# A change to a kernel

A Trainium2 kernel in raw Bass. Each change is traced through the code before it is run; then its result is given, and at the end why.

## The inputs

From the reference program:

~~~python
D_MODEL = 1024
BATCH = 1
SEQ = 512
DEPTH = 4
DEC_BATCH = 8
DEC_SEQ = 1
PAST_LEN = 1024
PAGE_SIZE = 128
N_MIXERS = 3
N_NSA = (DEPTH + 2) // 3
N_GDN = (DEPTH + 1) // 3
N_LRU = DEPTH // 3
NSA_DH = 64
NSA_HEADS = D_MODEL // NSA_DH
NSA_HPG = 4
NSA_KV = NSA_HEADS // NSA_HPG
NSA_Q = NSA_HEADS * NSA_DH
NSA_KVW = NSA_KV * NSA_DH
NSA_IN = NSA_Q + 6 * NSA_KVW + 3 * NSA_HEADS
ROT_DIM = NSA_DH // 4
ROPE_THETA = 500000.0
L_CMP = 32
L_SEL = 64
N_SEL = 16
WINDOW = 512
Q_BLOCK = 128
GDN_DK = 128
GDN_DV = 128
GDN_HEADS = D_MODEL // GDN_DV
GDN_QK = GDN_HEADS * GDN_DK
GDN_VW = GDN_HEADS * GDN_DV
GDN_CONV = 4
GDN_CONV_CH = 2 * GDN_QK + GDN_VW
GDN_IN = GDN_CONV_CH + GDN_VW + 2 * GDN_HEADS
GDN_CHUNK = 64
D_RNN = D_MODEL
LRU_BLOCKS = 8
LRU_BW = D_RNN // LRU_BLOCKS
LRU_CONV = 4
LRU_C = 8.0
D_FF = ((8 * D_MODEL // 3 + 127) // 128) * 128
FFN_CONV = 3
EPS = 1e-6
NEG = -1e30
FORCE = 1e4
kernel_name = 'nsa_gdn_rglru_hybrid_step'
~~~

The reference program's inputs, by name, type and shape:

~~~text
x_prompt: float32 [1, 512, 1024]
x_sample: float32 [8, 1, 1024]
cache_nsa_cmp: float32 [2, 80, 128, 2, 4, 64]
cache_nsa_sel: float32 [2, 80, 128, 2, 4, 64]
state_nsa_win: float32 [2, 8, 512, 2, 4, 64]
state_gdn_S: float32 [1, 8, 8, 128, 128]
state_gdn_conv: float32 [1, 8, 3, 3072]
state_lru_h: float32 [1, 8, 1024]
state_lru_conv: float32 [1, 8, 3, 1024]
state_ffn_conv: float32 [4, 8, 2, 5632]
page_table: int32 [8, 8]
norm_mix_g: float32 [4, 1024]
norm_ffn_g: float32 [4, 1024]
norm_final_g: float32 [1024]
nsa_w_in: float32 [2, 1024, 2608]
nsa_cmp_pe: float32 [2, 2, 32, 64]
nsa_cmp_w: float32 [2, 2, 32, 64, 64]
nsa_w_out: float32 [2, 1024, 1024]
gdn_w_in: float32 [1, 1024, 4112]
gdn_conv_w: float32 [1, 4, 3072]
gdn_A_log: float32 [1, 8]
gdn_dt_bias: float32 [1, 8]
gdn_norm_g: float32 [1, 128]
gdn_w_out: float32 [1, 1024, 1024]
lru_w_in: float32 [1, 1024, 2048]
lru_conv_w: float32 [1, 4, 1024]
lru_conv_b: float32 [1, 1024]
lru_w_ga: float32 [1, 8, 128, 128]
lru_b_ga: float32 [1, 1024]
lru_w_gx: float32 [1, 8, 128, 128]
lru_b_gx: float32 [1, 1024]
lru_lambda: float32 [1, 1024]
lru_w_out: float32 [1, 1024, 1024]
ffn_w_in: float32 [4, 1024, 5632]
ffn_conv_w: float32 [4, 3, 5632]
ffn_w_out: float32 [4, 2816, 1024]
~~~

## The kernel

This version passes the check below. Parts that the changes do not touch are left out, as marked.

~~~python
from contextlib import ExitStack
import concourse.bass as bass
from concourse import mybir
F32 = mybir.dt.float32
F32R = mybir.dt.float32r
BF16 = mybir.dt.bfloat16
I32 = mybir.dt.int32
ACT = mybir.ActivationFunctionType
ALU = mybir.AluOpType
AX = mybir.AxisListType.X
P = 128
D = 1024
KT = D // P
# ... lines 14 to 16 left out
H = N // 2
# ... lines 18 to 40 left out
        self.eng, self.sem, self.n, self.at = eng, sem, 0, 0
# ... lines 42 to 62 left out
    def ps(self, name, shape, dt=F32):
        return self.ctx.enter_context(self.nc.psum_tensor(f"{self.prefix}_{name}", shape, dt))
    def sem(self, name):
        self.sems.append(self.nc.alloc_semaphore(f"{self.prefix}_{name}"))
        return self.sems[-1]
class Ahead:
    def __init__(self, sc, g, gain, added, table_late=True):
# ... lines 70 to 74 left out
    def act(self, act, m):
        g = self.g
        if m == KT - 2 and self.table_late:
            act.activation(g.unused[:, 0:1], g.eps[:, 0:1], ACT.Sqrt)
# ... lines 79 to 82 left out
        if self.gain is not None:
            act.activation(self.hi[:, m, :], g.xt[:, m, :], ACT.Copy, scale=self.gain[:, m:m + 1]).then_inc(self.led, 1)
# ... lines 85 to 95 left out
    def pe(self, pe, ones):
        pe.wait_ge(self.gathered, KT - 2)
        for s in range(4):
            pe.matmul(self.g.ps[32 * s:32 * s + 32, 6, 0:Q], ones[:, 0:32], self.g.rstd[:, s * Q:(s + 1) * Q],
                      start=True, stop=False)
class Norm:
    def __init__(self, sc, g, gain, added=True):
# ... lines 103 to 115 left out
        self.projected = sc.sem("norm_projected")
        self.normed = sc.sem("norm_normed")
        self.hi_done = sc.sem("x_hi_done")
        self.lo_done = sc.sem("x_lo_done")
# ... lines 120 to 131 left out
    def pe_first(self, pe, weights):
        for u in range(2):
            for kt in range(KT):
                if kt == KT - 1:
                    pe.wait_ge(self.last_lo, 1)
                w_hi, w_lo = weights(u, kt)
                mm = three_products(pe, lambda h: self.g.ps[:, 2 * u + h, 0:H], w_hi, w_lo, self.hi[:, kt], self.lo[:, kt],
                                    kt == 0, kt == KT - 1)
                if kt == KT - 1:
                    mm.then_inc(self.projected, 1)
                elif u:
                    mm.then_inc(self.used, 1)
                if u == 0 and kt == 1:
                    self.pe_sums(pe)
                if u == 0 and kt == 4:
                    self.pe_spread(pe)
    def act_root(self, act, parts=True):
# ... lines 149 to 152 left out
        if parts:
            act.activation(self.hi[:, KT - 1, :], g.xt[:, KT - 1, :], ACT.Copy,
                           scale=self.gain[:, KT - 1:KT]).then_inc(self.last_hi, 1)
        act.wait_ge(self.summed, 1)
        act.activation(g.root[:, :], g.ps[:, 6, 0:Q], ACT.Sqrt, bias=g.eps[:, 0:1], scale=1.0 / D).then_inc(self.rooted, 1)
    def act_keep(self, act):
        act.wait_ge(self.spread, 1)
        act.activation(halves(self.scales), self.g.ps[:, 6:8, 0:H], ACT.Copy).then_inc(self.kept, 1)
    def lead(self, act, kt):
        act.wait_ge(self.normed, kt + 1)
        if kt < KT - 1:
            act.wait_ge(self.used, kt + 1)
        else:
            act.wait_ge(self.projected, 2)
        act.activation(self.hi[:, kt, :], self.g.xn[:, kt, :], ACT.Copy).then_inc(self.hi_done, 1)
    def dve_root(self, dve, parts=True):
        g = self.g
        if self.added:
            x = halves(g.xt[:, KT - 1, :])
            dve.tensor_tensor(x, x, g.ps[:, 4:6, 0:H], ALU.add).then_inc(self.x_done, 1)
# ... lines 173 to 179 left out
    def dve(self, dve, between):
        g = self.g
        dve.wait_ge(self.kept, 1)
        for kt in range(KT):
# ... lines 184 to 186 left out
            if kt >= 2:
                self.rest(dve, kt - 2)
        self.rest(dve, KT - 2)
        self.rest(dve, KT - 1)
    def rest(self, dve, kt):
        dve.wait_ge(self.hi_done, kt + 1)
        dve.tensor_tensor(self.lo[:, kt, :], self.g.xn[:, kt, :], self.hi[:, kt, :], ALU.subtract).then_inc(self.lo_done, 1)
    def scale(self, dve, u, out):
        dve.wait_ge(self.projected, u + 1)
        return dve.tensor_tensor(halves(out), self.g.ps[:, 2 * u:2 * u + 2, 0:H], halves(self.scales), ALU.mult)
def three_products(pe, out, w_hi, w_lo, x_hi, x_lo, start, stop):
    for k, (w, x) in enumerate(((w_hi, x_hi), (w_hi, x_lo), (w_lo, x_hi))):
        for h in range(2):
            mm = pe.matmul(out(h), w, x[:, h * H:(h + 1) * H], start=start and k == 0, stop=stop and k == 2)
    return mm
class First:
    def __init__(self, sc):
        self.raw = sc.sb("first_raw", [P, 2, KT * P])
# ... lines 205 to 208 left out
        self.hi_done = sc.sem("first_hi_done")
        self.n = 0
class Carry:
# ... lines 212 to 216 left out
    def load(self, sp):
        for c in range(4):
            src = self.srcs[c // 2][:, c % 2 * 4 * P:(c % 2 + 1) * 4 * P]
            sp.dma_start(self.piece(self.first.raw, c), src).then_inc(self.first.landed[c], 16)
    def leads(self, act, pieces):
        f = self.first
        for c in pieces:
            act.wait_ge(f.landed[c], 16 * (self.n + 1))
            act.activation(self.piece(f.hi, c), self.piece(f.raw, c), ACT.Copy).then_inc(f.hi_done, 1)
    def rests(self, dve, pieces):
        f = self.first
        for c in pieces:
            dve.wait_ge(f.hi_done, 4 * self.n + c + 1)
            dve.tensor_tensor(self.piece(f.lo, c), self.piece(f.raw, c), self.piece(f.hi, c), ALU.subtract)
class Weights:
    def __init__(self, sc, g, cols, raws, slots, shift=0, early=0, place=None):
# ... lines 233 to 237 left out
        self.raw, self.hi, self.lo = of(g.first.raw, own_raw, raws), of(g.first.hi, own_hi, slots), of(g.first.lo, own_lo, slots)
        self.raw_in = [sc.sem(f"w_raw_in{k}") for k in range(raws)]
        self.hi_done = sc.sem("w_hi_done")
        self.lo_done = sc.sem("w_lo_done")
# ... lines 242 to 246 left out
    def count_first(self, dve):
        dve.memset(self.g.unused[:, 1:2], 0.0).then_inc(self.hi_done, 2)
        dve.memset(self.g.unused[:, 2:3], 0.0).then_inc(self.lo_done, 2)
# ... lines 250 to 252 left out
    def load(self, sp, u, src, cols=None, parts=None):
        if u >= self.raws:
            sp.wait_ge(self.lo_done, u - self.raws + 1)
        raw = self.raw[self.raw_at(u)]
        if parts:
            raw = raw[:, 0:cols].rearrange("p (k c) -> p k c", k=parts)
        sp.dma_start(raw, src).then_inc(self.raw_in[self.raw_at(u)], 16)
    def lead(self, act, u):
        skipped = 1 if u % self.raws < self.early else 0
        act.wait_ge(self.raw_in[self.raw_at(u)], 16 * (u // self.raws + 1 - skipped))
        act.activation(self.hi[self.at(u)], self.raw[self.raw_at(u)], ACT.Copy).then_inc(self.hi_done, 1)
    def rest(self, eng, u):
        eng.wait_ge(self.hi_done, u + 1)
        eng.tensor_tensor(self.lo[self.at(u)], self.raw[self.raw_at(u)], self.hi[self.at(u)],
                          ALU.subtract).then_inc(self.lo_done, 1)
    def project(self, pe, u, out, norm, between=lambda kt: None):
        pe.wait_ge(self.lo_done, u + 1)
        for kt in range(KT):
            if u == 2:
                pe.wait_ge(norm.lo_done, kt + 1)
# ... lines 273 to 276 left out
def load_stage(nc, d, g, srcs):
    with ExitStack() as ctx:
        sc = Scope(nc, ctx, "load")
# ... lines 280 to 308 left out
        def _(act):
            act.wait_ge(made, 1)
            act.activation(g.unused[:, 0:1], g.eps[:, 0:1], ACT.Sqrt)
# ... lines 312 to 316 left out
        def _(dve):
            dve.memset(g.eps[:], EPS)
# ... lines 319 to 324 left out
def ffn_stage(nc, d, o, g, layer, srcs, next_gain):
    groups = ((0, 12), (12, 10))
    with ExitStack() as ctx:
        sc = Scope(nc, ctx, f"ffn{layer}")
        raw, w_hi, w_lo = [(ahead[:].rearrange("p u n -> p (u n)"), sc.sb(n, [P, 2 * KT * P], t)[:, :]) for n, t, ahead in
                           (("raw", F32, g.first.raw), ("w_hi", F32R, g.first.hi), ("w_lo", F32R, g.first.lo))]
# ... lines 331 to 341 left out
        ps = psf[:, :, :].rearrange("p (a b c) n -> p a b c n", a=2, b=2)
# ... lines 343 to 345 left out
        hi_done = sc.sem("hi_done")
        lo_done = sc.sem("lo_done")
        zeroed = sc.sem("zeroed")
        projected = sc.sem("projected")
        scaled = sc.sem("scaled")
        copied = sc.sem("copied")
# ... lines 352 to 374 left out
        def _(sp):
            def w_in_load(f, gi):
                s = f[1] % 2
                if not starts(f):
                    sp.wait_ge(lo_done, at(f, 1, 8 * gi - 1))
                src = d["ffn_w_in"][layer, bass.ds(at(f, 1, 0), 1)].rearrange("o p n -> p (o n)")
                sp.dma_start(raw[s], src).then_inc(raw_in[s], 16)
            for gi, (f0, n) in enumerate(groups):
# ... lines 383 to 390 left out
                for m in range(KT):
                    sp.wait_ge(lo_done, f0 + n + 8 * gi + m - 1)
                    sp.dma_start(raw[m % 2][:, 0:n * P], d["ffn_w_out"][layer, m, :, f0 * P:(f0 + n) * P]).then_inc(raw_in[m % 2], 16)
            if carry:
                sp.wait_ge(lo_done, FT + 2 * KT - 1)
# ... lines 396 to 401 left out
        def _(pool):
            pool.wait_ge(lo_done, 6)
# ... lines 404 to 408 left out
        def _(pe):
# ... lines 410 to 412 left out
            def three(bank, w, xh, xl, start, stop):
                for k, (wp, xp) in enumerate(((w_hi, xh), (w_hi, xl), (w_lo, xh))):
                    for h in range(2):
                        mm = pe.matmul(psf[:, bank + h, 0:H], wp[w[0]][:, w[1]:w[1] + P], xp[:, h * H:(h + 1) * H],
                                       start=start and k == 0, stop=stop and k == 2)
                return mm
            def second_tile():
                pe.wait_ge(lo_done, 2)
                pe.wait_ge(norm.kept, 1)
                for kt in range(KT):
                    pe.wait_ge(norm.lo_done, kt + 1)
                    for vg in range(2):
                        mm = three(4 + 2 * vg, (1, (vg * KT + kt) * P), norm.hi[:, kt], norm.lo[:, kt], kt == 0, kt == KT - 1)
                        if kt == KT - 1:
                            mm.then_inc(projected, 1)
            def tile(f, gi):
                s = f[1] % 2
                if starts(f):
                    return second_tile() if s else norm.pe_first(pe, first_part)
                pe.wait_ge(lo_done, at(f, 1, 8 * gi + 1))
                pe.wait_ge(copied, at(f, 2, -2))
                for vg in range(2):
                    for kt in range(KT):
                        mm = three(4 * s + 2 * vg, (s, (vg * KT + kt) * P), norm.hi[:, kt], norm.lo[:, kt],
                                   kt == 0, kt == KT - 1)
                    mm.then_inc(projected, 1)
            for gi, (f0, n) in enumerate(groups):
# ... lines 440 to 442 left out
                for m in range(KT):
                    pe.wait_ge(lo_done, f0 + n + 8 * gi + m + 1)
                    if m == 0:
                        pe.wait_ge(copied, 2 * (f0 + n) - 2)
# ... lines 447 to 458 left out
        def _(act):
            def split(gi, s, size, f=None, c=None):
# ... lines 461 to 463 left out
                act.activation(w_hi[s][:, 0:size], raw[s][:, 0:size], ACT.Copy).then_inc(hi_done, 1)
# ... lines 465 to 467 left out
            for kt in range(KT):
                norm.lead(act, kt)
            act.wait_ge(small_in, 32)
            def first_copy():
                for vg in range(2):
                    act.wait_ge(scaled, vg + 1)
                    act.activation(conv[:, 0, vg, :], pre[:, 0, vg, 2:2 + N], ACT.Copy,
                                   scale=conv_w[:, 3 * vg + 2:3 * vg + 3]).then_inc(copied, 1)
            def copy(f):
# ... lines 477 to 479 left out
                for vg in range(2):
# ... lines 481 to 484 left out
                    act.wait_ge(projected, at(f, 2, vg - 1))
                    src = ps[:, s, vg, :, 0:H]
                    act.activation(pre[:, s, vg, 2:2 + N].rearrange("p (h n) -> p h n", h=2), src, ACT.Copy)
                    tap = conv_w[:, bass.ds(at(f, 6, 3 * vg + 2), 1)]
                    act.activation(conv[:, s, vg, :].rearrange("p (h n) -> p h n", h=2), src, ACT.Copy,
                                   scale=tap).then_inc(copied, 1)
# ... lines 491 to 515 left out
        def _(dve):
            own = Steps(dve, dve_own)
            def split(s, size, count):
                dve.wait_ge(hi_done, count)
                dve.tensor_tensor(w_lo[s][:, 0:size], raw[s][:, 0:size], w_hi[s][:, 0:size], ALU.subtract).then_inc(lo_done, 1)
            dve.memset(pre[:, :, :, 0:2], 0.0).then_inc(zeroed, 1)
            dve.memset(g.unused[:, 1:2], 0.0).then_inc(hi_done, 1)
            dve.memset(g.unused[:, 2:3], 0.0).then_inc(lo_done, 1)
# ... lines 524 to 533 left out
            def taps(f, vg):
                dve.wait_ge(copied, at(f, 2, vg + 1))
# ... lines 536 to 556 left out
            for gi, (f0, n) in enumerate(groups):
# ... lines 558 to 569 left out
                for m in range(KT - gi):
                    dve.wait_ge(out_done, KT * gi + m + 1)
                    x = g.xt[:, m, :].rearrange("p (h n) -> p h n", h=2)
                    dve.tensor_tensor(x, x, psf[:, 2 * (m % 3):2 * (m % 3) + 2, 0:H], ALU.add).then_inc(added, 1)
# ... lines 574 to 580 left out
class OutProjection:
    def __init__(self, sc, g, w, first, hi, lo, carry, gain):
        self.carry = carry
        self.g, self.ps, self.w, self.first = g, g.ps, w, first
        self.hi, self.lo = hi, lo
        self.hi_done = sc.sem("y_hi_done")
        self.lo_done = sc.sem("y_lo_done")
# ... lines 588 to 590 left out
    def load(self, sp, src):
        for m in range(KT):
            self.w.load(sp, self.first + m, src[m])
        sp.wait_ge(self.w.lo_done, self.first + KT - 1)
        self.carry.load(sp)
    def lead(self, act, y, kt):
        act.activation(self.hi[:, kt, :], y[:, kt, :], ACT.Copy).then_inc(self.hi_done, 1)
    def rest(self, dve, y, kt):
        dve.wait_ge(self.hi_done, kt + 1)
        dve.tensor_tensor(self.lo[:, kt, :], y[:, kt, :], self.hi[:, kt, :], ALU.subtract).then_inc(self.lo_done, 1)
    def tile(self, pe, m, kt):
        if kt == 0:
            pe.wait_ge(self.w.lo_done, self.first + m + 1)
            if m >= 3:
                pe.wait_ge(self.added, KT - 2 if m == KT - 1 else m - 2)
        bank = 4 if m == KT - 1 else 2 * (m % 3)
        slot, part = self.w.at(self.first + m), slice(kt * P, (kt + 1) * P)
        mm = three_products(pe, lambda h: self.ps[:, bank + h, 0:H], self.w.hi[slot][:, part],
                            self.w.lo[slot][:, part], self.hi[:, kt], self.lo[:, kt], kt == 0, kt == KT - 1)
        if kt == KT - 1:
            mm.then_inc(self.done, 1)
# ... lines 612 to 619 stand in the diff
                self.tile(pe, m, kt)
    def pe(self, pe, then=lambda: None):
        for kt in range(KT):
            pe.wait_ge(self.lo_done, kt + 1)
            self.pe_first(pe, kt)
        then()
        self.pe_others(pe)
    def act(self, act):
        for m in range(KT - 1):
            if m + self.w.slots < KT:
                act.wait_ge(self.done, m + 1)
                self.w.lead(act, self.first + m + self.w.slots)
# ... lines 632 to 635 left out
    def dve(self, dve, rests=False, then=lambda m: None):
        for m in range(KT - 1):
            dve.wait_ge(self.done, m + 1)
            x = halves(self.g.xt[:, m, :])
            dve.tensor_tensor(x, x, self.ps[:, 2 * (m % 3):2 * (m % 3) + 2, 0:H], ALU.add).then_inc(self.added, 1)
            if rests and m + self.w.slots < KT:
                self.w.rest(dve, self.first + m + self.w.slots)
            self.ahead.dve(dve, m)
            then(m)
# ... lines 645 to 666 left out
def lru_stage(nc, d, o, g, srcs):
    with ExitStack() as ctx:
        sc = Scope(nc, ctx, "lru")
        small = sc.sb("small", [P, KT, 8])
# ... lines 671 to 675 left out
        raw = sc.sb("raw_gate", [P, 3, N])
        r = sc.sb("r", [P, 2, N])
        i_g = sc.sb("i", [P, 2, N])
# ... lines 679 to 682 left out
        gelu = raw
        y = g.xn
        rate = sc.sb("rate", [P, 2, KT])
        rtmp = sc.sb("rtmp", [P, 4, KT])
        last = sc.sb("last", [P, KT, 11])
        y_hi, y_lo = [sc.sb(n, [P, KT, N], F32R) for n in ("y_hi", "y_lo")]
        ps = g.ps
        norm = Norm(sc, g, g.norm_g[:, 2, :])
        w_in = Weights(sc, g, KT * P, 3, 3, early=2)
        proj = OutProjection(sc, g, w_in, 2 * KT, y_hi, y_lo, Carry(g.first, srcs), g.norm_g[:, 4 + 2, :])
        small_in = sc.sem("small_in")
        zeroed = sc.sem("zeroed")
# ... lines 695 to 702 stand in the diff
        finished = sc.sem("finished")
        abs_done = sc.sem("abs_done")
        exp_done = sc.sem("exp_done")
        rate_done = sc.sem("rate_done")
        act_own = sc.sem("act_own")
        dve_own = sc.sem("dve_own")
        stored = sc.sem("stored")
        block = ctx.enter_context(nc.Block())
        @block.sync
        def _(sp):
# ... lines 713 to 715 left out
            sp.dma_start(small[:], d["lru_small"]).then_inc(small_in, 16)
# ... lines 717 to 719 left out
            for u in range(3, 2 * KT):
                w_in.load(sp, u, w_src(u))
            proj.load(sp, d["lru_w_out"])
            sp.wait_ge(finished, KT)
            sp.dma_start(o["lru_last"], last[:]).then_inc(stored, 16)
            sp.dma_start(o["lru_h"], hs[:, :, T - 1:N]).then_inc(stored, 16)
            sp.dma_start(o["lru_old"], state[:, :, 1:3, :]).then_inc(stored, 16)
            sp.wait_ge(stored, 48)
        @block.tensor
        def _(pe):
# ... lines 730 to 736 stand in the diff
                                       xc[:, n % 3, h * H:(h + 1) * H], start=True, stop=True)
                mm.then_inc(gates_done, 1)
            norm.pe_first(pe, w_in.part)
            pe.wait_ge(small_in, 64)
            for n in range(1, KT):
# ... lines 742 to 754 stand in the diff
            norm.act_keep(act)
            w_in.lead(act, 2)
            for kt in range(KT):
                norm.lead(act, kt)
                if kt == KT - 2:
                    act.wait_ge(projected, 1)
                    w_in.lead(act, 3)
            act.wait_ge(small_in, 64)
            own = Steps(act, act_own)
            def halves(ap):
                return ap.rearrange("p (h n) -> p h n", h=2)
            def gates(n):
                s = n % 2
                act.wait_ge(gates_done, n + 1)
# ... lines 769 to 780 stand in the diff
            act.activation(xc[:, 0, :], pre[:, 0, 3:3 + N], ACT.Identity, bias=small[:, 0, 4:5],
                           scale=small[:, 0, 3:4]).then_inc(copied, 1)
# ... lines 783 to 789 stand in the diff
                s = n % 2
                act.wait_ge(projected, 2 * n + 1)
                if n >= 2:
                    act.wait_ge(convolved, n - 1)
                if n >= 3:
                    act.wait_ge(finished, n - 2)
                act.activation(halves(pre[:, s, 3:3 + N]), ps[:, 0:2, 0:H], ACT.Copy)
# ... lines 797 to 812 stand in the diff
            own = Steps(dve, dve_own)
            w_in.count_first(dve)
            dve.memset(pre[:, :, 0:3], 0.0).then_inc(zeroed, 1)
            norm.dve_root(dve)
            def between(kt):
                if kt == 1:
                    norm.scale(dve, 0, pre[:, 0, 3:3 + N]).then_inc(scaled, 1)
                if kt == 2:
                    w_in.rest(dve, 2)
            norm.dve(dve, between)
            w_in.rest(dve, 3)
            norm.scale(dve, 1, raw[:, 0, :]).then_inc(scaled, 1)
            dve.wait_ge(small_in, 64)
            dve.wait_ge(zeroed, 1)
            lam = small[:, :, 7]
# ... lines 828 to 838 left out
            def recur(n):
                s = n % 2
                bb, decay = root[:, s], a[:, s]
                dve.wait_ge(rooted, n + 1)
                own.did(dve.scalar_tensor_tensor(bb[:, :], decay[:, :], 1.0, bb[:, :], ALU.add, ALU.mult))
                own.did(dve.tensor_tensor(i_g[:, s, :], i_g[:, s, :], xc[:, n % 3, :], ALU.mult))
                own.settle()
                own.did(dve.tensor_tensor(bb[:, :], bb[:, :], i_g[:, s, :], ALU.mult))
                own.settle()
                own.did(dve.tensor_tensor_scan(hs[:, n, 0:T], decay[:, 0:T], bb[:, 0:T], 0.0, ALU.mult, ALU.add))
                own.did(dve.tensor_tensor(hs[:, n, T:N], decay[:, T:N], h0[:, n, :], ALU.mult))
                own.settle()
                own.did(dve.tensor_tensor(hs[:, n, T:N], hs[:, n, T:N], bb[:, T:N], ALU.add))
                own.settle()
                dve.wait_ge(gelued, n + 1)
# ... lines 854 to 860 stand in the diff
                    own.did(dve.scalar_tensor_tensor(u[:, 0:T], x[:, j:j + T], small[:, n, j:j + 1], u[:, 0:T],
                                                     ALU.mult, ALU.add))
                    ins = dve.scalar_tensor_tensor(u[:, T:N], state[:, n, j, :], small[:, n, j:j + 1], u[:, T:N],
                                                   ALU.mult, ALU.add)
                    if j:
                        own.did(ins)
                        own.settle()
                    else:
# ... lines 869 to 883 stand in the diff
def gdn_first(d):
    return [d["gdn_w_in"][0, :, u * KT * P:(u + 1) * KT * P] for u in range(2)]
def gdn_project(nc, d, o, g, v):
    with ExitStack() as ctx:
        sc = Scope(nc, ctx, "gdnp")
        w_ab = sc.sb("w_ab", [P, KT, GR])
        taps_w = sc.sb("taps", [P, GH, 3, 4])
        state = sc.sb("state", [P, GH, 3, 3, B])
        heads_w = sc.sb("head_w", [GH, 2])
        decay = sc.sb("decay", [GH, 1])
        pre = sc.sb("pre", [P, 3, 3 + N])
        conv = sc.sb("conv", [P, 3, N])
        sq = sc.sb("sq", [P, 2, N])
        rs = sc.sb("rs", [P, H])
# ... lines 898 to 900 left out
        ps = g.ps
# ... lines 902 to 909 left out
        projected = norm.projected
        pre_done = sc.sem("pre_done")
        copied = sc.sem("copied")
# ... lines 913 to 943 left out
        def _(pe):
            def a_and_b():
                pe.wait_ge(small_in, 80)
                for kt in range(KT):
                    for h in range(2):
                        mm = pe.matmul(ps[0:GR, 6 + h, 0:H], w_ab[:, kt, :], g.xn[:, kt, h * H:(h + 1) * H],
                                       start=(kt == 0), stop=(kt == KT - 1))
                mm.then_inc(ab_done, 1)
            norm.pe_first(pe, w.part)
            def sums(h):
# ... lines 954 to 958 left out
                for i in range(4):
                    mm = pe.matmul(ps[32 * i:32 * i + 32, 6, 0:H], g.ones[:, 0:32],
                                   sq[:, i // 2, i % 2 * H:(i % 2 + 1) * H], start=True, stop=True)
                mm.then_inc(summed, 1)
            def spread_root(h, t):
# ... lines 964 to 967 left out
                for u in range(2):
                    mm = pe.matmul(ps[:, bank + u, 0:H], pick[:, 2 * t + u, :], rs[:, :], start=True, stop=True)
                mm.then_inc(spread, 1)
            for h in range(GH):
                for t in range(4):
                    at = 4 * h + t
                    if at >= 2:
                        if at == 3:
                            pe.wait_ge(pre_done, 1)
                        elif at > 3:
                            pe.wait_ge(copied, at - 2)
                        end = at == 4 * GH - 1
                        w.project(pe, at, lambda u: ps[:, 2 * (at % 3) + u, 0:H], norm,
                                  lambda kt: sums(h) if end and kt == 6 else None).then_inc(projected, 1)
# ... lines 982 to 988 left out
            pe.wait_ge(copied, 4 * GH - 1)
# ... lines 990 to 995 left out
        def _(act):
            norm.act_root(act)
            norm.act_keep(act)
            act.wait_ge(projected, 1)
            w.lead(act, 2)
            for kt in range(KT):
                norm.lead(act, kt)
                if kt == KT - 2:
                    act.wait_ge(projected, 2)
                    w.lead(act, 3)
            def lead(at):
                if at + 2 < 4 * GH:
                    w.lead(act, at + 2)
            act.wait_ge(zeroed, 1)
            act.wait_ge(small_in, 80)
            for h in range(GH):
                for t in range(3):
                    at = 4 * h + t
                    if at < 2:
                        act.wait_ge(pre_done, at + 1)
                        act.activation(conv[:, t, :], pre[:, t, 3:3 + N], ACT.Copy,
                                       scale=taps_w[:, 0, t, 3:4]).then_inc(copied, 1)
                        continue
                    act.wait_ge(projected, at + 1)
                    lead(at)
# ... lines 1021 to 1023 left out
                    src = ps[:, 2 * (at % 3):2 * (at % 3) + 2, 0:H]
                    act.activation(pre[:, t, 3:3 + N].rearrange("p (h n) -> p h n", h=2), src, ACT.Copy)
                    act.activation(conv[:, t, :].rearrange("p (h n) -> p h n", h=2), src, ACT.Copy,
                                   scale=taps_w[:, h, t, 3:4]).then_inc(copied, 1)
                    if h == 0 and t == 2:
                        act.wait_ge(ab_done, 1)
                        act.activation(soft[:, 0, :].rearrange("p (h n) -> p h n", h=2), ps[0:GH, 6:8, 0:H], ACT.Identity,
                                       bias=heads_w[:, 1:2])
                        act.activation(v.rows[32:GR, :].rearrange("p (h n) -> p h n", h=2), ps[32:GR, 6:8, 0:H],
                                       ACT.Sigmoid).then_inc(ab_copied, 1)
# ... lines 1034 to 1041 left out
                def root():
# ... lines 1043 to 1045 left out
                    act.activation(rs[:, :], ps[:, 6, 0:H], ACT.Sqrt, bias=g.eps[:, 0:1]).then_inc(rooted, 1)
                if h == GH - 1:
                    act.activation(g.unused[:, 0:1], g.eps[:, 0:1], ACT.Sqrt)
                    root()
                at = 4 * h + 3
                act.wait_ge(projected, at + 1)
                lead(at)
                act.activation(v.gate[:, h, :].rearrange("p (h n) -> p h n", h=2),
                               ps[:, 2 * (at % 3):2 * (at % 3) + 2, 0:H], ACT.Silu).then_inc(copied, 1)
# ... lines 1055 to 1063 left out
        def _(dve):
# ... lines 1065 to 1069 left out
            def between(kt):
                if kt == 1:
                    norm.scale(dve, 0, pre[:, 0, 3:3 + N]).then_inc(pre_done, 1)
                if kt == 2:
                    w.rest(dve, 2)
            norm.dve(dve, between)
            w.rest(dve, 3)
# ... lines 1077 to 1079 left out
            def taps(h, t):
                dve.wait_ge(copied, 4 * h + t + 1)
# ... lines 1082 to 1089 left out
            def scale(h, t):
# ... lines 1091 to 1093 left out
                dve.scalar_tensor_tensor(x, x, CH ** -0.5 if t == 0 else 1.0, ps[:, bank:bank + 2, 0:H], ALU.mult,
# ... lines 1095 to 1136 left out
            def rest(at):
                if 2 <= at and at + 2 < 4 * GH:
                    w.rest(dve, at + 2)
            for h in range(GH):
                rest(4 * h)
                taps(h, 0)
                rest(4 * h + 1)
# ... lines 1144 to 1146 left out
                rest(4 * h + 2)
# ... lines 1148 to 1150 left out
                rest(4 * h + 3)
# ... lines 1152 to 1166 left out
def gdn_mix(nc, d, o, g, v, srcs):
# ... lines 1168 to 1174 left out
    with ExitStack() as ctx:
        sc = Scope(nc, ctx, "gdnm")
# ... lines 1177 to 1179 left out
        buf.update({n: g.first.raw[:, s, :].rearrange("p (x j c) -> p x j c", x=2, j=4)
# ... lines 1181 to 1185 left out
        half_buf = sc.sb("halves", [P, len(half_names) * 8 * HALF])
# ... lines 1187 to 1203 left out
        gates = sc.sb("gates", [P, 2, GH, B])
# ... lines 1205 to 1213 left out
        proj = OutProjection(sc, g, w, 0, v.y_hi, g.xn_parts, Carry(g.first, srcs), g.norm_g[:, 4 + 1, :])
# ... lines 1215 to 1242 left out
        ps = g.ps[:, :, :].rearrange("p (x b) (j c) -> p x b j c", x=2, j=4)
# ... lines 1244 to 1271 left out
        def _(pe):
# ... lines 1273 to 1286 left out
            def half_turns(x, bank, src, halves):
                for j in range(4):
                    for half in halves:
                        mm = pe.matmul(ps[half, x, bank, j, low], src[half, x, j, low], g.ident[half, half], start=True, stop=True)
                return mm
            for c in range(NCH):
# ... lines 1293 to 1299 left out
                if c == 0:
                    pe.wait_ge(gates_made, 1)
                    pe.matmul(psb[:, 7, 0:2 * pairs], g.ones, gates[:, :, :, :].rearrange("p w h b -> p (w h b)"),
# ... lines 1303 to 1431 left out
            for kt in range(KT):
                pe.wait_ge(proj.lo_done, kt + 1)
                proj.pe_first(pe, kt)
                if kt + 2 < GH:
                    spread_root(kt + 2)
            for m in range(2, KT):
                for kt in range(KT):
# ... lines 1439 to 1442 left out
                    if m == KT - 1 and kt == KT - 2:
                        pe.wait_ge(updated, 8)
                        proj.ahead.pe(pe, g.ones)
                    proj.tile(pe, m, kt)
        @block.scalar
        def _(act):
            def run(x, out, src, func=ACT.Copy):
                act.activation(out, src, func).then_inc(act_did[x], 1)
            for c in range(NCH):
# ... lines 1452 to 1456 left out
                if c == 0:
# ... lines 1458 to 1460 left out
                    act.activation(beta[:, :, 0, :], psb[:, 7, pairs:2 * pairs].rearrange("p (s r) -> p s r", s=4),
                                   ACT.Copy).then_inc(beta_done, 1)
# ... lines 1463 to 1465 left out
                for x in range(2):
                    after(act, "pe", x, "turn_l", c)
                    act.activation(buf["lower"][:, x, :, low], ps[:, x, 0, :, low], ACT.Copy)
# ... lines 1469 to 1491 left out
            act.activation(g.unused[:, 0:1], g.eps[:, 0:1], ACT.Sqrt)
            act.wait_ge(turned, 1)
            act.activation(k_rows, psb[:, 0, 0:P], ACT.Copy)
            act.activation(v_rows, psb[:, 0, P:2 * P], ACT.Copy).then_inc(rows_done, 1)
            act.wait_ge(qk_summed, 1)
            act.activation(sums[:, :], psb[:, 2, 0:pairs], ACT.Copy).then_inc(rows_done, 1)
# ... lines 1498 to 1500 left out
            for h in range(GH):
                act.activation(sq[:, h, 0:T], v.y[:, h, 0:T], ACT.Square).then_inc(squared, 1)
                if h == GH - 3:
                    act.wait_ge(solved, 1)
                    act.activation(read_rows, psb[:, 4, 0:P], ACT.Copy).then_inc(read_copied, 1)
            w.lead(act, 0)
# ... lines 1507 to 1509 left out
            act.activation(roots, psb[:, 6, 0:Q], ACT.Sqrt, bias=g.eps[:, 0:1], scale=1.0 / P).then_inc(rooted, 1)
            w.lead(act, 1)
            w.lead(act, 2)
# ... lines 1513 to 1710 left out
        sc = Scope(nc, ctx, "gdn")
# ... lines 1712 to 1723 left out
def halves(ap):
    return ap.rearrange("p (h n) -> p h n", h=2)
# ... lines 1726 to 1758 left out
def nsa_base(nc, d, o, g, v, layer, j):
# ... lines 1760 to 1767 left out
    with ExitStack() as ctx:
        sc = Scope(nc, ctx, f"nsab{j}")
# ... lines 1770 to 1776 left out
        bias = sc.sb("bias", [P, 2])
        ps = g.ps
# ... lines 1779 to 1808 left out
        projected = norm.projected
        copied = sc.sem("copied")
# ... lines 1811 to 1844 left out
        def raw(i):
# ... lines 1846 to 1849 left out
        def _(sp):
# ... lines 1851 to 1859 left out
            def pages(b, half):
                if b == 1 and half == 0:
                    sp.wait_ge(norm.lo_done, KT)
# ... lines 1863 to 1874 left out
            for u in range(1, 22):
# ... lines 1876 to 1889 left out
                if u == 8:
                    sp.wait_ge(copied, 4)
# ... lines 1892 to 1903 left out
        def _(pe):
# ... lines 1905 to 1927 left out
            for u in range(2, 16):
                if u >= 3:
                    pe.wait_ge(copied, u - 2)
                pe.wait_ge(w.lo_done, u + 1)
                for kt in range(KT):
                    if u == 2:
                        pe.wait_ge(norm.lo_done, kt + 1)
# ... lines 1935 to 1937 left out
                    if kt == KT - 1:
                        mm.then_inc(projected, 1)
# ... lines 1940 to 1943 left out
            def v_step(p, kt):
                u, k = [(16 + m, kt - k0) for m, (q, k0, n) in enumerate(v_units) if q == p and k0 <= kt < k0 + n][0]
                if k == 0:
                    pe.wait_ge(w.lo_done, u + 1)
# ... lines 1948 to 1951 left out
                for tt in range(5):
                    if kt == 0:
                        pe.wait_ge(*((copied, 16) if p == 0 else (v_copied, tt + 1)))
# ... lines 1955 to 1960 left out
                if u - 16 < 5 and kt + 1 == v_units[u - 15][1] or kt == KT - 1:
                    mm.then_inc(projected, 1)
# ... lines 1963 to 2050 left out
        def _(act):
            norm.act_root(act)
            norm.act_keep(act)
            act.wait_ge(projected, 1)
            w.lead(act, 2)
            for kt in range(KT):
                norm.lead(act, kt)
                if kt == KT - 2:
                    act.wait_ge(projected, 2)
                    w.lead(act, 3)
            def rope_swap(i, r):
                act.wait_ge(copied, first_turn + r + 1)
# ... lines 2063 to 2066 left out
                for base in (0, 64):
                    for k in range(2):
                        here, there = base + 8 * k, base + 8 - 8 * k
                        act.dma_start(swap[here:here + 8, r % 2, :], raw(i)[there:there + 8, :]).then_inc(swapped[r % 2], 16)
# ... lines 2071 to 2076 left out
            def compress_copies(n):
# ... lines 2078 to 2083 left out
                for kv, half, src in own_blocks(n, 0, PAGES if n else 4):
                    to = (cmp_s[half, 2 * kv:2 * kv + 2, (n - 1) * NCMP:n * NCMP] if n else v.cmp_p[half, 2 * kv:2 * kv + 2, :])
                    ins = act.activation(to.rearrange("p g (t c) -> p g t c", c=4), src[half], ACT.Identity,
                                         bias=bias[half, kv:kv + 1])
                ins.then_inc(cmp_copied, 1)
            act.wait_ge(copied, 2)
            for u in range(2, 16):
                i = order[u]
                act.wait_ge(projected, u + 1)
                act.activation(halves(raw(i)), ps[:, 2 * (u % 3):2 * (u % 3) + 2, 0:H], ACT.Copy,
                               scale=0.125 if i < 8 else 1.0).then_inc(copied, 1)
# ... lines 2095 to 2099 left out
            def c_store(k):
                act.wait_ge(c_scored, k + 1)
                act.activation(c_turn[:, k, :], ps[:, 5, :], ACT.Copy).then_inc(c_stored, 1)
            def v_copies(p):
                act.wait_ge(projected, 19 + 3 * p)
                if p == 0:
                    act.wait_ge(compressed, 1)
                for tt in range(5):
                    rows = slice(0, P if tt < 4 else B)
                    src = ps[rows, tt, 0:VC]
                    if p == 0:
                        act.activation(v.vtn[rows, tt, VC:512], src[:, 0:512 - VC], ACT.Copy)
                        gates = v.gate[:, tt, :] if tt < 4 else v.gate_new[0:B, :]
# ... lines 2113 to 2118 left out
            act.wait_ge(projected, 17)
            w.lead(act, 18)
            act.wait_ge(projected, 18)
# ... lines 2122 to 2127 left out
            act.wait_ge(projected, 20)
            w.lead(act, 21)
            act.wait_ge(cv_turned, 1)
            act.activation(v.cmp_v[:, :, :].rearrange("p a (g n) -> p a g n", g=2),
                           ps[0:PCMP, 7, 0:2 * P].rearrange("p (a g n) -> p a g n", a=2, g=2)[:, :, ::-1, :],
                           ACT.Copy).then_inc(cv_copied, 1)
            act.wait_ge(s_shifted, 1)
            act.activation(prob, prob, ACT.Exp, bias=nmax[:, 0:1], accum_out=total[:, 0:1]).then_inc(s_exped, 1)
            for m in range(2):
                act.wait_ge(c_turned, m + 1)
                act.activation(v.pct[:, 2 * m:2 * m + 2].rearrange("p i k n -> p (i k n)"), ps[:, 5, :],
                               ACT.Copy).then_inc(c_copied, 1)
                if m == 0:
                    act.wait_ge(s_turned, 1)
                    act.activation(prob_t[:, :, :].rearrange("p h n -> p (h n)"), ps[:, 6, 0:2 * P], ACT.Copy).then_inc(s_copied, 1)
            act.wait_ge(cv_turned, 2)
            act.activation(v_tok[:, :, :].rearrange("p h (a g n) -> p (h a) g n", a=2, g=2),
                           ps[:, 7, :].rearrange("p (h g n) -> p h g n", h=4, g=2)[:, :, ::-1, :], ACT.Copy).then_inc(cv_copied, 1)
# ... lines 2146 to 2149 left out
        def _(pool):
# ... lines 2151 to 2153 left out
            pool.wait_ge(copied, 2)
# ... lines 2155 to 2157 left out
        def _(dve):
# ... lines 2159 to 2163 left out
            def between(kt):
                if kt == 1:
                    norm.scale(dve, 0, raw(order[0])).then_inc(copied, 1)
# ... lines 2167 to 2170 left out
            norm.scale(dve, 1, raw(order[1])).then_inc(copied, 1)
# ... lines 2172 to 2177 left out
            dve.wait_ge(copied, 4)
# ... lines 2179 to 2293 left out
def nsa_attend(nc, d, o, g, v, j, srcs):
# ... lines 2295 to 2301 left out
    with ExitStack() as ctx:
        sc = Scope(nc, ctx, f"nsat{j}")
# ... lines 2304 to 2324 left out
        ps = g.ps
        proj = OutProjection(sc, g, w, 0, v.y_hi, y_lo, Carry(g.first, srcs), g.norm_g[:, 4 + 3 * j, :])
# ... lines 2327 to 2332 left out
        copied = [sc.sem(f"copied{g2}") for g2 in range(2)]
# ... lines 2334 to 2370 left out
        def _(sp):
# ... lines 2372 to 2380 left out
            sp.wait_ge(w.lo_done, KT - 1)
# ... lines 2382 to 2390 left out
        def _(pe):
# ... lines 2392 to 2405 left out
            def turn(s):
                pe.wait_ge(scaled, s + 1)
                for g2 in range(2):
                    if s >= 1:
                        pe.wait_ge(copied[g2], s)
# ... lines 2411 to 2413 left out
            def values(u):
                if u >= 1:
                    pe.wait_ge(out_lo, u)
                for x, (i, t, col) in enumerate(groups[u]):
# ... lines 2418 to 2421 left out
                    for br in range(2):
                        for g2 in range(2):
                            pe.wait_ge(copied[g2], 2 * u + br + 1)
# ... lines 2425 to 2527 left out
        def _(act):
            def exps(s):
# ... lines 2530 to 2533 left out
                for x, (i, t, at) in enumerate(groups[s // 2]):
                    cols = slice(at, at + (i + 1) * P)
                    for g2 in range(2):
                        ins = act.activation(prob[s % 4][:, g2, cols], ps[:, 2 * (s % 2) + g2, cols], ACT.Exp,
                                             bias=nmax[:, s % 4, x, g2:g2 + 1],
                                             accum_out=total[:, s // 2 % 2, x, 2 * (s % 2) + g2:2 * (s % 2) + g2 + 1])
                ins.then_inc(exped, 1)
            def copy_t(s):
# ... lines 2542 to 2544 left out
                act.activation(prob_t[:, s % 4, 0, :], ps[:, 4, :], ACT.Copy).then_inc(copied[0], 1)
            def place(u):
                act.wait_ge(valued, u + 1)
                out, src = outputs(v.y_hi, u)
                act.activation(out, src, ACT.Copy).then_inc(out_hi, 1)
# ... lines 2550 to 2562 left out
            def sample_new_copy():
                act.wait_ge(s_turned, 4)
                act.activation(s_new_t[:, :, :].rearrange("p b n -> p (b n)"), ps[0:B, 7, 0:2 * P],
                               ACT.Copy).then_inc(s_copied, 1)
# ... lines 2567 to 2599 left out
        def _(dve):
# ... lines 2601 to 2612 left out
            def factors(u):
# ... lines 2614 to 2620 left out
                for x, (i, t, at) in enumerate(groups[u]):
                    gates = v.gate[:, i, 16:48].rearrange("p (b a t) -> p b a t", b=2, a=2)[:, :, :, t]
# ... lines 2623 to 2633 left out
            def copy_t(s):
# ... lines 2635 to 2637 left out
                dve.tensor_copy(prob_t[:, s % 4, 1, :], ps[:, 5, :]).then_inc(copied[1], 1)
            def rest(u):
                dve.wait_ge(out_hi, u + 1)
                out, src = outputs(y_lo, u)
                hi, src = outputs(v.y_hi, u)
                dve.tensor_tensor(out, src, hi, ALU.subtract).then_inc(out_lo, 1)
# ... lines 2644 to 2729 left out
        sc = Scope(nc, ctx, f"nsa{j}")
# ... lines 2731 to 2758 left out
def final_stage(nc, d, o, g):
    with ExitStack() as ctx:
        sc = Scope(nc, ctx, "final")
# ... lines 2762 to 2773 left out
        def _(dve):
            norm.dve_root(dve, parts=False)
            dve.wait_ge(norm.spread, 1)
            for kt in range(KT):
                dve.scalar_tensor_tensor(halves(g.xn[:, kt, :]), halves(g.xt[:, kt, :]), g.norm_g[:, 8, kt:kt + 1],
                                         g.ps[:, 6:8, 0:H], ALU.mult, ALU.mult).then_inc(normed, 1)
# ... lines 2780 to 2798 left out
        sc = Scope(nc, ctx, "all")
# ... lines 2800 to 2808 left out
        g.unused = sc.sb("unused", [P, 3])
# ... lines 2810 to 2813 left out
        g.ps = sc.ps("ps", [P, 8, 512])
        g.eps = sc.sb("eps", [P, 1])
# ... lines 2816 to 2874 left out
def feature_major(a, lead=()):
# ... lines 2876 to 2882 left out
def lay_out(i):
# ... lines 2884 to 2901 left out
    small = np.concatenate([i["lru_conv_w"][0], i["lru_conv_b"], i["lru_b_ga"], i["lru_b_gx"], i["lru_lambda"]])
# ... lines 2903 to 2911 left out
    gates = w[:, 4096:].reshape(KT, P, 2, 8).transpose(1, 0, 2, 3)
# ... lines 2913 to 2927 left out
    gates = w[:, :, 2560:].reshape(2, D, 3, 2, 2, 4).transpose(0, 1, 2, 4, 3, 5).reshape(2, D, 48)
# ... lines 2929 to 3002 left out
~~~

## The check

Each version is built for the chip and then run in the instruction-level simulator with its race detector on. The run must end, and the outputs must be finite and agree with the reference within bounds. A version can fail by a data race, a semaphore race, a deadlock, NaN or inf, wrong values, a read of memory that it has not written, or a refusal by the build. The simulator fills memory that was never written with NaN and refuses most reads of bytes that still belong to an earlier tile.

## Change 1, to the kernel above

~~~diff
--- before.py
+++ after.py
@@ -612,8 +612,8 @@
     def pe_first(self, pe, kt):
         for m in range(2):
             self.tile(pe, m, kt)
-    def pe_others(self, pe):
-        for m in range(2, KT):
+    def pe_others(self, pe, begun=2):
+        for m in range(begun, KT):
             for kt in range(KT):
                 if m == KT - 1 and kt == KT - 2:
                     self.ahead.pe(pe, self.g.ones)
@@ -695,8 +695,10 @@
         projected = norm.projected
         scaled = sc.sem("scaled")
         copied = sc.sem("copied")
+        raw_copied = sc.sem("raw_copied")
         convolved = sc.sem("convolved")
         gates_done = sc.sem("gates_done")
+        gates_read = sc.sem("gates_read")
         activated = sc.sem("activated")
         rooted = sc.sem("rooted")
         gelued = sc.sem("gelued")
@@ -730,7 +732,7 @@
             def gate_products(n):
                 pe.wait_ge(convolved, n + 1)
                 if n >= 1:
-                    pe.wait_ge(activated, n)
+                    pe.wait_ge(gates_read, n)
                 for w in range(2):
                     for h in range(2):
                         mm = pe.matmul(ps[:, 4 + 2 * w + h, 0:H], w_gates[:, w, n, :],
@@ -742,13 +744,27 @@
                 for w in range(2):
                     if n == 1:
                         pe.wait_ge(scaled, w + 1)
+                    elif w == 0:
+                        pe.wait_ge(copied, n)
                     else:
-                        pe.wait_ge(copied, 2 * (n - 1) + w + 1)
+                        pe.wait_ge(raw_copied, n - 1)
                     w_in.project(pe, 2 * n + w, lambda h: ps[:, 2 * w + h, 0:H], norm).then_inc(projected, 1)
                 gate_products(n - 1)
-            gate_products(KT - 1)
-            pe.wait_ge(copied, 2 * KT)
-            proj.pe(pe, then=lambda: pe.wait_ge(activated, KT))
+            pe.wait_ge(copied, KT)
+            pe.wait_ge(raw_copied, KT - 1)
+            for kt in range(KT - 2):
+                if kt == 2:
+                    gate_products(KT - 1)
+                pe.wait_ge(proj.lo_done, kt + 1)
+                proj.pe_first(pe, kt)
+            pe.wait_ge(gates_read, KT)
+            for kt in range(KT - 2):
+                proj.tile(pe, 2, kt)
+            for kt in range(KT - 2, KT):
+                pe.wait_ge(proj.lo_done, kt + 1)
+                proj.pe_first(pe, kt)
+                proj.tile(pe, 2, kt)
+            proj.pe_others(pe, begun=3)
         @block.scalar
         def _(act):
             norm.act_root(act)
@@ -769,12 +785,18 @@
                 if n >= 2:
                     act.wait_ge(finished, n - 1)
                 own.did(act.activation(halves(r[:, s, :]), ps[:, 4:6, 0:H], ACT.Sigmoid, bias=small[:, n, 5:6]))
-                act.activation(halves(i_g[:, s, :]), ps[:, 6:8, 0:H], ACT.Sigmoid, bias=small[:, n, 6:7])
+                act.activation(halves(i_g[:, s, :]), ps[:, 6:8, 0:H], ACT.Sigmoid,
+                               bias=small[:, n, 6:7]).then_inc(gates_read, 1)
                 own.settle()
                 act.wait_ge(rate_done, 1)
                 act.activation(t2[:, s, :], r[:, s, :], ACT.Tanh, scale=rate[:, 0, n:n + 1])
                 act.activation(a[:, s, :], r[:, s, :], ACT.Exp, scale=rate[:, 1, n:n + 1]).then_inc(activated, 1)
                 act.wait_ge(activated, n + 1)
+                if n == KT - 2:
+                    act.wait_ge(finished, KT - 2)
+                    proj.lead(act, y, KT - 3)
+                if n:
+                    act.wait_ge(raw_copied, n)
                 act.activation(gelu[:, n % 3, :], raw[:, n % 3, :], ACT.Gelu_apprx_tanh).then_inc(gelued, 1)
                 act.activation(root[:, s, :], t2[:, s, :], ACT.Sqrt).then_inc(rooted, 1)
             act.wait_ge(scaled, 1)
@@ -783,7 +805,6 @@
             act.wait_ge(projected, 2)
             w_in.lead(act, 4)
             act.wait_ge(scaled, 2)
-            act.activation(g.unused[:, 0:1], g.eps[:, 0:1], ACT.Copy).then_inc(copied, 1)
             act.wait_ge(abs_done, 1)
             act.activation(rtmp[:, 1, :], rtmp[:, 0, :], ACT.Exp, scale=-1.0).then_inc(exp_done, 1)
             for n in range(1, KT):
@@ -797,16 +818,15 @@
                 act.activation(halves(xc[:, n % 3, :]), ps[:, 0:2, 0:H], ACT.Identity, bias=small[:, n, 4:5],
                                scale=small[:, n, 3:4]).then_inc(copied, 1)
                 w_in.lead(act, 2 * n + 3)
+                if n >= 3:
+                    act.wait_ge(finished, n - 2)
+                    proj.lead(act, y, n - 3)
                 act.wait_ge(projected, 2 * n + 2)
-                act.activation(halves(raw[:, n % 3, :]), ps[:, 2:4, 0:H], ACT.Copy).then_inc(copied, 1)
                 w_in.lead(act, 2 * n + 4)
                 gates(n - 1)
-            act.wait_ge(projected, 2 * KT)
-            for kt in range(KT):
-                if kt == KT - 2:
-                    gates(KT - 1)
-                act.wait_ge(finished, kt + 1)
-                proj.lead(act, y, kt)
+            gates(KT - 1)
+            act.wait_ge(finished, KT)
+            proj.lead(act, y, KT - 1)
             proj.act(act)
         @block.vector
         def _(dve):
@@ -854,7 +874,7 @@
                 dve.tensor_tensor(y[:, n, :], hs[:, n, :], gelu[:, n % 3, :], ALU.mult).then_inc(finished, 1)
             for n in range(KT):
                 s = n % 2
-                dve.wait_ge(copied, 2 * n + 1)
+                dve.wait_ge(copied, n + 1)
                 x, u = pre[:, s, :], xc[:, n % 3, :]
                 dve.tensor_copy(last[:, n, :], x[:, T:T + 11])
                 for j in (2, 1, 0):
@@ -869,15 +889,23 @@
                         ins.then_inc(convolved, 1)
                 if n >= 1:
                     w_in.rest(dve, 2 * n + 3)
+                    dve.wait_ge(projected, 2 * n + 2)
+                    dve.tensor_copy(halves(raw[:, n % 3, :]), ps[:, 2:4, 0:H]).then_inc(raw_copied, 1)
                 w_in.rest(dve, 2 * n + 4)
+                if n >= 3:
+                    proj.rest(dve, y, n - 3)
+                if n == KT - 1:
+                    proj.rest(dve, y, KT - 3)
                 if n >= 1:
                     recur(n - 1)
                 else:
                     rates()
-            for kt in range(KT):
-                if kt == KT - 2:
-                    recur(KT - 1)
-                proj.rest(dve, y, kt)
+            dve.wait_ge(finished, KT - 1)
+            dve.wait_ge(proj.hi_done, KT - 2)
+            dve.tensor_copy(y_hi[:, KT - 2, :], y[:, KT - 2, :]).then_inc(proj.hi_done, 1)
+            proj.rest(dve, y, KT - 2)
+            recur(KT - 1)
+            proj.rest(dve, y, KT - 1)
             proj.dve(dve, rests=True)
 GH = 8
 GR = 40
~~~

### Trace

1. Hunks, in order.
 - `pe_others` gains `begun=2`; other callers keep m = 2..7.
 - New semaphores `raw_copied` and `gates_read`.
 - `gate_products(n)` waits for `gates_read` >= n instead of `activated` >= n (banks 4-7).
 - PE loop: banks 0-1 wait for `copied` >= n, banks 2-3 for `raw_copied` >= n-1. The tail interleaves tiles 0, 1 and 2 with the last gate product.
 - ACT `gates`: the second Sigmoid increments `gates_read`; `gates(6)` does the lead of y[5]; the gelu waits for `raw_copied`.
 - ACT: the filler increment of `copied` goes. The leads of y[0..4] move into the loop, the raw copy leaves ACT, and the tail has only lead 7.
 - DVE: waits for `copied` >= n+1, copies raw from banks 2-3, does rests 0..5 in the loop, and makes y_hi[6] itself.

2. Counts of `copied`. ACT now increments once per n: 1 after xc[0], n+1 after xc[n]. The DVE wait `copied, n + 1` therefore names exactly xc[n]. PE at n=2 waits for `copied` >= 2, the ACT read of banks 0-1 for n=1, and project(4) overwrites that. At n=1 both w use `scaled` 1 and 2, the DVE reads of the first two projections. After the loop, `copied` >= 8 frees banks 0-1 and `raw_copied` >= 7 frees banks 2-3. No consumer of the old 2n counts is left in the printed lines of this stage.

3. Raw buffer. DVE writes raw[n%3] after `projected` >= 2n+2. Could raw[1] at n=7 still be in use from n=4? Its last reader is recur(4), which gives `finished` 5. ACT at n=7 waits for `finished` >= 5 before the `pre` copy and before lead(17), and DVE waits for the weights' `hi_done` of 17 in `w_in.rest(dve, 17)` just before the raw copy. The gelu of n=4 was seen through `gelued` >= 5. At n=3, raw[0]: `finished` >= 1 in the same way. n=1 and n=2 use fresh slots. RAW: gelu(n) waits for `raw_copied` >= n; gelu(0) has raw[0] from `scaled` >= 2, which ACT still waits for. Neither direction is open.

4. Banks 4-7. Does `gates_read` cover the first Sigmoid, which reads banks 4-5? It precedes the second on ACT, and the Trainium skill's PSUM page calls the ScalarE queue strict FIFO; the increment sits on the second engine instruction itself, not on a trailing nop. So both banks are released. Dropping `activated` for PE also touches xc[n%3]: ACT rewrites it at n+3 after `finished` >= n+1, which follows `rooted`, `activated` and `gates_done` n+1.

5. Middle trip, n=5, looking for a cycle. ACT needs `projected` 11, `convolved` 4, `finished` 3 (recur(2), DVE trip 4). Lead(13) and lead(14) need loads that wait for `lo_done` 11 and 12, from rests 10 and 11 in DVE trips 3 and 4. Lead of y[2] needs `finished` 3. Then `projected` 12: PE project(11) needs `raw_copied` 4 (DVE trip 4) and `lo_done` 12. gates(4) needs `gates_done` 5: `convolved` 5 from DVE trip 4 and `gates_read` 4 from gates(3). It also needs `raw_copied` 4. DVE trip 5: rest(13), `projected` 12, raw copy, rest(14), proj.rest(2) with y's `hi_done` 3, recur(4) after gates(4). Every arrow points backwards.

6. First trip, n=1. PE project(2) and (3) follow `scaled`; DVE trip 0 needs `copied` 1 and lead(4), which ACT does after `projected` 2, and then rates() runs. ACT's exp needs `abs_done`, whose increment is among left-out lines that the diff does not move. gates(0) needs `convolved` 1 and `rate_done`, both from trip 0.

7. Last trip. DVE n=7 does rest(17), raw copy 7, rest(18), proj.rest(4), then proj.rest(5), which needs y `hi_done` 6. That comes from gates(6), which waits for `gates_done` 7 and `finished` 6. gates_done 7 needs `convolved` 7 and `gates_read` 6; `finished` 6 is recur(5), DVE trip 6. The lead stands before the gelu and root that recur(6) needs, so there is no loop. recur(6) then gives `finished` 7.

8. Leads by index: ACT does 0..4 at n=3..7, 5 in gates(6), 7 in the tail; DVE does 6. Rests: 0..4, 5, 6, 7. Each block appears once and in count order. Is `hi_done` raced by two incrementers? DVE waits for `hi_done` >= 6 before its increment, so ACT's first six increments have landed. rest(6) waits for 7 before recur(7), and ACT's last increment, the eighth in all, waits for `finished` 8 from recur(7). The sequence is fixed.

9. New operands. `dve.tensor_copy(y_hi[:, 6, :], y[:, 6, :])` is SBUF to SBUF, FP32 to F32R; DVE already writes F32R in `rest`. The `finished` >= 7 wait covers the same-engine RAW on y. The raw copy reads PSUM fp32 into SBUF, legal for VectorE. `halves` in the DVE body is the module-level function; the local one belongs to ACT. y_hi and y_lo are their own allocations, so early writes displace nothing.

10. PE tail. kt 0 and 1 of tiles 0 and 1 need y `lo_done` 1 and 2 and weights' `lo_done` 17 and 18, all from DVE up to trip 7. At kt=2 gate_products(7) needs `convolved` 8 and `gates_read` 7. It starts groups in banks 4-7 while banks 0-3 hold open sums; the skill's PSUM page limits the clearing of `has_written` to the written bank, so those sums survive. kt 2..5 need `lo_done` 6, DVE trip 7. Then `gates_read` >= 8 precedes tile 2 in bank 4: gates(7) needs only `gates_done` 8, `finished` 6, `rate_done` 1, `raw_copied` 7 and its own chain. Tile 2's weight needs `lo_done` 19 from rest(18).

11. kt 6 and 7: `done` rises in order m = 0, 1, 2, matching DVE's `done` >= m+1. `begun=3` continues with m=3 in bank 0, waiting for `added` >= 1 and `lo_done` 20 from rest(19), which follows `done` 1. Weight slots 16, 17, 18 stay until their `done`. `ahead.pe` is still reached at m=7 and writes bank 6 after `gates_read` 8.

12. Removed waits: ACT's `projected` >= 16 survives as `2 * n + 2` at n=7; PE's final `activated` >= 8 only guarded banks 4-7, now guarded by `gates_read`. Two more semaphores are few, though the stage's total cannot be formed.

13. No fault found. The riskiest access is tile 2 writing bank 4 right behind the last gate reads, closed by `pe.wait_ge(gates_read, KT)`; next is the shared `hi_done`, closed by the waits for 6, 7 and `finished` 8. The forecast is a pass.

Verdict before the run: it passes the check (chance of passing: 88 in 100).

### Result

The version passed the check. It also gave the right result on a Trainium2 chip.

## Why change 1 passed

A near version failed with a semaphore race:

~~~text
SemaphoreRace: Activation (I-23914) increments semaphore 134:lru_copied from 4 to 5 and is not ordered after PE (I-22841)'s wait for it >= 4, which can be met by DVE (I-24224) (incremented it to 4) and also by this update: on hardware the wait may pass after either.
~~~

From that version to this one:

~~~diff
--- before.py
+++ after.py
@@ -696,4 +696,5 @@
         scaled = sc.sem("scaled")
         copied = sc.sem("copied")
+        raw_copied = sc.sem("raw_copied")
         convolved = sc.sem("convolved")
         gates_done = sc.sem("gates_done")
@@ -744,9 +745,12 @@
                     if n == 1:
                         pe.wait_ge(scaled, w + 1)
+                    elif w == 0:
+                        pe.wait_ge(copied, n)
                     else:
-                        pe.wait_ge(copied, 2 * (n - 1) + w + 1)
+                        pe.wait_ge(raw_copied, n - 1)
                     w_in.project(pe, 2 * n + w, lambda h: ps[:, 2 * w + h, 0:H], norm).then_inc(projected, 1)
                 gate_products(n - 1)
-            pe.wait_ge(copied, 2 * KT)
+            pe.wait_ge(copied, KT)
+            pe.wait_ge(raw_copied, KT - 1)
             for kt in range(KT - 2):
                 if kt == 2:
@@ -792,5 +796,6 @@
                     act.wait_ge(finished, KT - 2)
                     proj.lead(act, y, KT - 3)
-                act.wait_ge(copied, 2 * n + 2)
+                if n:
+                    act.wait_ge(raw_copied, n)
                 act.activation(gelu[:, n % 3, :], raw[:, n % 3, :], ACT.Gelu_apprx_tanh).then_inc(gelued, 1)
                 act.activation(root[:, s, :], t2[:, s, :], ACT.Sqrt).then_inc(rooted, 1)
@@ -801,5 +806,4 @@
             w_in.lead(act, 4)
             act.wait_ge(scaled, 2)
-            act.activation(g.unused[:, 0:1], g.eps[:, 0:1], ACT.Copy).then_inc(copied, 1)
             act.wait_ge(abs_done, 1)
             act.activation(rtmp[:, 1, :], rtmp[:, 0, :], ACT.Exp, scale=-1.0).then_inc(exp_done, 1)
@@ -871,5 +875,5 @@
             for n in range(KT):
                 s = n % 2
-                dve.wait_ge(copied, 2 * n + 1)
+                dve.wait_ge(copied, n + 1)
                 x, u = pre[:, s, :], xc[:, n % 3, :]
                 dve.tensor_copy(last[:, n, :], x[:, T:T + 11])
@@ -887,5 +891,5 @@
                     w_in.rest(dve, 2 * n + 3)
                     dve.wait_ge(projected, 2 * n + 2)
-                    dve.tensor_copy(halves(raw[:, n % 3, :]), ps[:, 2:4, 0:H]).then_inc(copied, 1)
+                    dve.tensor_copy(halves(raw[:, n % 3, :]), ps[:, 2:4, 0:H]).then_inc(raw_copied, 1)
                 w_in.rest(dve, 2 * n + 4)
                 if n >= 3:
~~~

The place most easily broken is the release of PSUM banks 2-3, because the raw copy moves from ACT to DVE while the copy of banks 0-1 stays on ACT. Each copy now has its own counter with one incrementing engine: ACT raises `copied`, and DVE raises `raw_copied`. PE's second projection therefore waits in `pe.wait_ge(raw_copied, n - 1)` for the very DVE read that it would overwrite.

The near version raised `copied` from both engines. ACT made 1 (xc[0]), 2 (the filler) and 3 (xc[1]). DVE's raw copy for n=1 made 4, and ACT's xc[2] made 5. PE's wait for 4, from `2 * (n - 1) + w + 1` at n=2, w=1, was meant for DVE's copy. ACT's xc[2] increment needs `projected` 5, which PE produces before that wait. Nothing printed puts it after DVE's copy. It could supply the fourth count, and project(5) could overwrite banks 2-3 unread.

The message names that triple: Activation, PE and DVE on `lru_copied` at >= 4. The instruction-to-line match is likely, since the ids are not printed in the code. The rule is that a wait must not be meetable by another increment that is ordered neither after the wait nor after the increments that the wait counts.

The trace in hindsight. The forecast was right. Step 2 decided it for `copied`: "ACT increments once per n", so each count names one xc copy, and step 3 ties raw[n%3] to `raw_copied` from DVE. Neither step asks what a counter shared by both engines would have done; only step 8 asks that, for the y `hi_done`.

Step 5 is false in "`finished` 3 (recur(2), DVE trip 4)": `recur(n - 1)` puts recur(2) in trip 3. The order it argues still holds.

Step 6 rests on left-out lines for `abs_done` and `rate_done`. The pass settles those for the simulator, and the right result on the chip is consistent with it. It also settles the step 8 doubt about two engines raising `hi_done`.

To carry over. When a copy moves to another engine but keeps raising a semaphore that the old engine also raises, check for each wait whether the other engine's next increment can arrive first; if it can, the count no longer says which PSUM banks have been read.
